# A change to a kernel

A Trainium2 kernel in raw Bass. Each change is traced through the code before it is run; then its result is given, and at the end why.

## The inputs

From the reference program:

~~~python
D_MODEL = 1024
BATCH = 1
SEQ = 1024
DEPTH = 1
DEC_BATCH = 8
DEC_SEQ = 8
PAST_LEN = 1024
PAGE_SIZE = 128
HG_HEADS = 4
HG_DK = 128
HG_DV = 128
HG_KW = HG_HEADS * HG_DK
HG_WIDTH = HG_HEADS * HG_DV
HG_CHUNK = 32
FOX_HEADS = 8
FOX_DH = 64
FOX_WIDTH = FOX_HEADS * FOX_DH
Q_BLOCK = 128
D_FF = 4 * D_MODEL
N_BRANCH = 2
N_MOD = 6
RMS_EPS = 1e-6
SPLIT_SIZES = (HG_KW, HG_KW, HG_WIDTH, HG_WIDTH, FOX_WIDTH, FOX_WIDTH, FOX_WIDTH, FOX_HEADS, N_BRANCH * D_MODEL)
IN_COLS = sum(SPLIT_SIZES)
SPLIT_IDX = [int(i) for i in np.cumsum(SPLIT_SIZES)[:-1]]
kernel_name = "hybrid_hgrn2_fox_adaln_step"
_drawn_inputs = setup_inputs
def setup_inputs(seed: int = 0) -> dict:
    key = jax.random.key(seed)
    ks = jax.random.split(key, 32)
    f32 = jnp.float32
    def nrm(k, shape, scale):
        return jax.random.normal(k, shape, f32) * scale
    n_pages = PAST_LEN // PAGE_SIZE
    n_used = DEC_BATCH * n_pages
    n_phys = n_used + max(1, n_used // 4)
    page_table = jax.random.permutation(ks[0], n_phys)[:n_used].reshape(DEC_BATCH, n_pages).astype(jnp.int32)
    return {
        'x_prompt': nrm(ks[1], (BATCH, SEQ, D_MODEL), 1.0),
        'x_sample': nrm(ks[2], (DEC_BATCH, DEC_SEQ, D_MODEL), 1.0),
        'c_prompt': nrm(ks[3], (BATCH, D_MODEL), 1.0),
        'c_sample': nrm(ks[4], (DEC_BATCH, D_MODEL), 1.0),
        'cache_k': nrm(ks[5], (DEPTH, n_phys, PAGE_SIZE, FOX_HEADS, FOX_DH), 1.0),
        'cache_v': nrm(ks[6], (DEPTH, n_phys, PAGE_SIZE, FOX_HEADS, FOX_DH), 1.0),
        'cache_logf': jax.nn.log_sigmoid(2.0 + nrm(ks[7], (DEPTH, n_phys, PAGE_SIZE, FOX_HEADS), 1.0)),
        'state_hgrn': nrm(ks[8], (DEPTH, DEC_BATCH, HG_HEADS, HG_DK, HG_DV), 0.5),
        'page_table': page_table,
        'ada_w': nrm(ks[9], (DEPTH, D_MODEL, N_MOD * D_MODEL), 0.5 * D_MODEL ** -0.5),
        'ada_b': nrm(ks[10], (DEPTH, N_MOD * D_MODEL), 0.02),
        'norm_mix_pre': 1.0 + nrm(ks[11], (DEPTH, D_MODEL), 0.02),
        'norm_mix_post': 1.0 + nrm(ks[12], (DEPTH, D_MODEL), 0.02),
        'norm_mlp_pre': 1.0 + nrm(ks[13], (DEPTH, D_MODEL), 0.02),
        'norm_mlp_post': 1.0 + nrm(ks[14], (DEPTH, D_MODEL), 0.02),
        'w_in': nrm(ks[15], (DEPTH, D_MODEL, IN_COLS), D_MODEL ** -0.5),
        'hgrn_lower_bounds': nrm(ks[16], (DEPTH + 1, HG_KW), 0.1),
        'hgrn_onorm': 1.0 + nrm(ks[17], (DEPTH, HG_DV), 0.02),
        'fox_b_f': 2.0 + nrm(ks[18], (DEPTH, FOX_HEADS), 0.1),
        'w_br_h': nrm(ks[19], (DEPTH, HG_WIDTH, D_MODEL), HG_WIDTH ** -0.5),
        'w_br_f': nrm(ks[20], (DEPTH, FOX_WIDTH, D_MODEL), FOX_WIDTH ** -0.5),
        'w_out': nrm(ks[21], (DEPTH, D_MODEL, D_MODEL), D_MODEL ** -0.5),
        'w_mlp_up': nrm(ks[22], (DEPTH, D_MODEL, D_FF), D_MODEL ** -0.5),
        'w_mlp_down': nrm(ks[23], (DEPTH, D_FF, D_MODEL), D_FF ** -0.5),
    }
def setup_inputs(seed=0):
    import zlib
    import numpy as np
    out = dict(_drawn_inputs(seed))
    spreads = {}
    factors = {'norm_mix_pre': 2.936,
     'norm_mix_post': 62.491,
     'norm_mlp_pre': 80.337,
     'norm_mlp_post': 113.319,
     'hgrn_onorm': 23.368,
     'cache_v': 2.953,
     'cache_logf': 64.0,
     'cache_k': 3.017}
    for name, (base, spread) in spreads.items():
        noise = np.random.default_rng([zlib.crc32(name.encode()), seed]).standard_normal(out[name].shape)
        drawn = base * np.exp(spread * noise) if base else spread * noise
        out[name] = __import__('jax').numpy.asarray(drawn.astype(out[name].dtype))
    for name, factor in factors.items():
        out[name] = (out[name] * factor).astype(out[name].dtype)
    return out
~~~

## The kernel

This version passes the check below. Parts that the changes do not touch are left out, as marked.

~~~python
from contextlib import ExitStack
import concourse.bass as bass
from concourse import mybir
F32 = mybir.dt.float32
F32R = mybir.dt.float32r
BF16 = mybir.dt.bfloat16
I32 = mybir.dt.int32
ALU = mybir.AluOpType
ACT = mybir.ActivationFunctionType
AX = mybir.AxisListType.X
P = 128
NEG = -1e30
EPS = 1e-6
HG_CHUNK = 32
def build_layer(nc, x_prompt, x_sample, c_prompt, c_sample, cache_k, cache_v, cache_logf, state_hgrn, page_table,
                ada_w, ada_b, norm_mix_pre, norm_mix_post, norm_mlp_pre, norm_mlp_post, w_in, hgrn_lower_bounds,
                hgrn_onorm, fox_b_f, w_br_h, w_br_f, w_out, w_mlp_up, w_mlp_down,
                y_prompt, y_sample, k_prompt, v_prompt, logf_prompt, s_prompt, k_sample, v_sample, logf_sample,
                s_sample):
    _, L, D = x_prompt.shape
    NB, LS, _ = x_sample.shape
    TS = NB * LS
    T = L + TS
    KD = D // P
    NT = L // P
    _, NPHYS, PAGE, FH, DH = cache_k.shape
    NPG = page_table.shape[1]
    PAST = NPG * PAGE
    HH, DK, DV = state_hgrn.shape[2:]
    HW, FW = HH * DK, FH * DH
    FF = w_mlp_up.shape[2]
    NM = ada_w.shape[2] // P
    NC = 1 + NB
    G = FW // P
    CP = P // HG_CHUNK
    NCH = L // HG_CHUNK
    NM1 = 2 * KD
    MB = 512
    NMB = FF // MB
    UT = MB // P
    assert (L, D, TS, PAGE, DK, DV, DH, KD, G, HH) == (1024, 1024, 64, P, P, P, 64, 8, 4, 4)
    O_HQ, O_HF, O_HI, O_HG = 0, HW, 2 * HW, 3 * HW
    O_FQ, O_FK, O_FV = 4 * HW, 4 * HW + FW, 4 * HW + 2 * FW
    O_FF = O_FV + FW
    O_MG = O_FF + FH
# ... lines 46 to 48 left out
    NV = V_L1 + HH
    U_FF, U_FOX, U_HG = 0, 1, 1 + 3 * G
    U_MG = U_HG + 4 * HH
    U_OUT = U_MG + 2 * KD
    U_MLP = U_OUT + KD
# ... lines 54 to 66 left out
    ck_v = cache_k[0].rearrange("g p h d -> g p (h d)")
    cv_v = cache_v[0].rearrange("g p h d -> g p (h d)")
    cl_v = cache_logf[0]
    x1_dram = nc.dram_tensor("x1_scratch", [P, KD, T], F32, kind="Internal").ap()
    with ExitStack() as ctx:
        def sb(name, shape, dt=F32):
            return ctx.enter_context(nc.sbuf_tensor(name, shape, dt))
        def sem(name):
            return ctx.enter_context(nc.semaphore(name))
# ... lines 76 to 78 left out
        ident = sb("ident", [P, P])
# ... lines 80 to 91 left out
        reset = sb("reset", [P, T])
# ... lines 93 to 107 left out
        v_new, k_new_tok = new_tok[0:TS, :], new_tok[TS:2 * TS, :]
        nmax, sums, rinv = sb("nmax", [P, 2]), sb("sums", [P, 16]), sb("rinv", [P, 2])
        pages = sb("pages", [1, NB * NPG], I32)
        with nc.sbuf_tensor("mix", [P, G + HH, T], F32) as mix:
            pass
        u_hi, u_lo = sb("u_hi", [P, UT, T], F32R), sb("u_lo", [P, UT, T], F32R)
        WORK = 15360
        work = sb("work", [P, WORK])
        def cut(at, *shape, rows=P):
            n = 1
            for s in shape:
                n *= s
            assert at + n <= WORK
            v = work[0:rows, at:at + n]
            if len(shape) == 2:
                v = v.rearrange("p (a b) -> p a b", b=shape[1])
            if len(shape) == 3:
                v = v.rearrange("p (a b c) -> p a b c", b=shape[1], c=shape[2])
            return v
        psum = ctx.enter_context(nc.psum_tensor("psum", [P, 8 * 512], F32))
        def bank(i, a=0, b=512, rows=P):
            return psum[0:rows, 512 * i + a:512 * i + b]
        SIDE = (T - 512) // 2
        PIECES = [(0, SIDE), (SIDE, SIDE + 512), (SIDE + 512, T)]
        def acc(slot):
            return psum[:, 1536 * slot + 512 - SIDE:1536 * slot + 512 - SIDE + T]
# ... lines 134 to 137 left out
        vecs_landed, pages_landed, past_logf_landed, x_landed, xs_landed = map(
            sem, ("vecs_landed", "pages_landed", "past_logf_landed", "x_landed", "xs_landed"))
        consts_ready, dve_consts_ready = sem("consts_ready"), sem("dve_consts_ready")
        ada_landed = [sem(f"ada_landed{i}") for i in range(3)]
        ada_used, vecs_tr, vecs_copied, c_ready, mod_ready, mod_done = map(
            sem, ("ada_used", "vecs_tr", "vecs_copied", "c_ready", "mod_ready", "mod_done"))
        x_sumsq, x_ms, x_rstd, x_scaled, h_tr, h_raw, h_split = map(
            sem, ("x_sumsq", "x_ms", "x_rstd", "x_scaled", "h_tr", "h_raw", "h_split"))
# ... lines 146 to 152 left out
        sk_landed, sv_landed, sq_ready, sk_tr, sk_copied_dve, sk_copied_act, ss_ready, smax_ready, sexp_ready = map(
            sem, ("sk_landed", "sv_landed", "sq_ready", "sk_tr", "sk_copied_dve", "sk_copied_act", "ss_ready",
                  "smax_ready", "sexp_ready"))
        sp_ready, sp_tr, spt_ready, spv_done, so_copied, s_scores_done = map(
            sem, ("sp_ready", "sp_tr", "spt_ready", "spv_done", "so_copied", "s_scores_done"))
        sig_ready, f_ready, g_ready, b_ready, eb_ready, hg_ops, hv_tr, hv_copied, hkd_tr, hkd_copied = map(
            sem, ("sig_ready", "f_ready", "g_ready", "b_ready", "eb_ready", "hg_ops", "hv_tr", "hv_copied", "hkd_tr",
                  "hkd_copied"))
# ... lines 161 to 180 left out
        order = ("pe", "act", "dve", "pool")
        passed = {e: sem(f"waits_passed_{e}") for e in order + ("sp",)}
        def past_waits(eng, me):
            eng.sem_inc(passed[me], 1)
        def phase_end(eng, me, k, wait=True):
            eng.drain().then_inc(done_of[me], 1)
            if not wait:
                return
            for o in order:
                if o != me:
                    eng.wait_ge(done_of[o], k)
        def split_hi(act, n, slot, landed):
            act.wait_ge(raw_landed[slot], landed)
            if not (isinstance(n, int) and n < 2):
                act.wait_ge(unit_done, n - 1)
            nc.scalar.activation(w_hi[:, slot, :], w_raw[:, slot, :], ACT.Copy).then_inc(w_hi_ready, 1)
        def split_lo(dve, n, slot):
            dve.wait_ge(w_hi_ready, n + 1)
            nc.vector.tensor_sub(w_lo[:, slot, :], w_raw[:, slot, :], w_hi[:, slot, :].bitcast(F32))\
                .then_inc(w_lo_ready, 1)
        def number(base, per, it, j):
            return base + j + per * it, (base + j) % 2, 16 * ((base + j) // 2 + 1) + 16 * (per // 2) * it
        def project(pe, n, slot, acc_no=None, acc_slot=None, acc_free=False, parts_ready=None):
            acc_no, acc_slot = (n, slot) if acc_no is None else (acc_no, acc_slot)
            hi, lo = h_hi, h_lo
# ... lines 206 to 221 left out
        xs_tile = cut(12288, 1024, rows=TS)
        h_tmp = [cut(13312, 512), cut(13824, 512)]
        junk = cut(14336, 1024)
        mix_tail = mix[:, :, :].rearrange("p a b -> p (a b)")[:, NT * 1024:]
        vec_rows, c_rows = cut(13312, P, rows=NV), cut(13312 + P, P, rows=NC * KD)
        xall = mix[:, :, :].rearrange("p a b -> p (a b)")[:, 0:NT * 1024].rearrange("p (t n) -> p t n", n=1024)
        past_lf = mix_tail.rearrange("p (g b h) -> p g b h", b=NB, h=FH)
# ... lines 229 to 240 left out
        sK, sKT, sV = cut(0, NPG, FW), cut(4096, G, PAST), cut(8192, NPG, FW)
        sP = cut(12288, PAST + TS, rows=TS)
        sPT = cut(13376, NPG + 1, TS)
        sQ_room = cut(13376 + 576, G * (TS + 2 * LS))
        sQ = sQ_room[:, 0:G * TS].rearrange("p (g c) -> p g c", c=TS)
        sQ_own = sQ_room.rearrange("p (g c) -> p g c", c=TS + 2 * LS)
        sPick = cut(13376 + 896, TS, rows=TS)
        sNeg = cut(13376 + 960, TS // 2, rows=TS).bitcast(BF16)
        hK, hF, hE, hN, hQ, hV, hS = (cut(T * i, T) for i in range(7))
        hg_at = 7 * T
        hB = cut(hg_at, T)
        v_by_chunk = hV[:, 0:2 * CP * P].rearrange("p (i c v) -> p i c v", c=CP, v=P)
# ... lines 253 to 278 left out
        BR_BANK = (6, 7, 6, 6, 7, 6)
        SUM_BANK = {1: 6, 2: 7, 3: 6}
        def by_batch(ap):
            return ap.rearrange("p (b l) -> p b l", l=LS)
        def per_batch(v, d):
            return v[:, d, 1:NC].unsqueeze(2).broadcast_to([P, NB, LS])
        block = ctx.enter_context(nc.Block())
        @block.sync
        def _(sp):
            def rows(at, n, src):
                sp.dma_start(vec_rows[at:at + n, :], src).then_inc(vecs_landed, 16)
# ... lines 290 to 306 left out
            def load(n, slot, src, width=P):
                if not (isinstance(n, int) and n < 2):
                    sp.wait_ge(w_lo_ready, n - 1)
                    if not isinstance(n, int):
                        past_waits(sp, "sp")
                sp.dma_start(w_raw[:, slot, :].rearrange("p (k n) -> p k n", n=width), src)\
                    .then_inc(raw_landed[slot], 16)
            load(U_FF, 0, w_in_v[:, :, O_FF:O_FF + P])
            for g in range(G):
                for j, off in enumerate((O_FK, O_FV, O_FQ)):
                    n, slot, _ = number(U_FOX, 0, 0, 3 * g + j)
                    load(n, slot, w_in_v[:, :, off + P * g:off + P * g + P])
            def load_heads(first, last):
                for i in range(first, last):
                    h, off = i // 4, (O_HF, O_HQ, O_HI, O_HG)[i % 4]
                    load(U_HG + i, (U_HG + i) % 2, w_in_v[:, :, off + P * h:off + P * h + P])
            def load_pages(page, dst, src, landed):
                for g in range(NPG):
                    sp.dma_start(dst[:, g, :], src[bass.ds(page[g], 1), :, :].rearrange("a p n -> p (a n)"))\
                        .then_inc(landed, 16)
            def page_numbers(b):
                return [sp.value_load(pages[0:1, bass.ds(b * NPG + g, 1)], min_val=0, max_val=NPHYS - 1)
                        for g in range(NPG)]
            load_heads(0, 2)
            sp.wait_ge(pages_landed, 16)
            page = page_numbers(0)
            for e in order:
                sp.wait_ge(done_of[e], 3)
            load_pages(page, sK, ck_v, sk_landed)
            load_pages(page, sV, cv_v, sv_landed)
            with sp.Fori(1, NB) as b:
                page = page_numbers(b)
                sp.wait_ge(sk_tr, 8 * b)
                past_waits(sp, "sp")
                load_pages(page, sK, ck_v, sk_landed)
                sp.wait_ge(spv_done, b)
                past_waits(sp, "sp")
                load_pages(page, sV, cv_v, sv_landed)
            load_heads(2, 4 * HH)
            with sp.Fori(0, KD // 2) as it:
                for dd in range(2):
                    for j in range(2):
# ... lines 349 to 361 left out
            for d in range(KD):
                sp.wait_ge(fin_copied, d + 1)
                sp.dma_start(yp_v[:, :, P * d:P * d + P], out_tok[d % 2][:, 0:NT, :]).then_inc(fin_stored[d % 2], 16)
                sp.dma_start(ys_v[:, P * d:P * d + P], out_tok[d % 2][0:TS, NT, :]).then_inc(fin_stored[d % 2], 16)
            for i in range(2):
                sp.wait_ge(fin_stored[i], 16 * KD)
        @block.gpsimd
        def _(pool):
# ... lines 370 to 385 left out
            pool.affine_select(out=causal_neg[:, :], in_=causal_neg[:, :], compare_op=ALU.is_ge, fill=NEG, base=0,
                               pattern=[[-1, P]], channel_multiplier=1)
            def keep(ap, base, pattern, mul, fill):
                pool.affine_select(out=ap, in_=ap, compare_op=ALU.is_ge, fill=fill, base=base, pattern=pattern,
                                   channel_multiplier=mul)
            def chunks_only(ap, n, c):
                v = ap.rearrange("p (a b) -> p a b", b=c)
                keep(ap, 0, [[1, n]], -1, 0.0)
                pool.drain()
                keep(v, 0, [[-c, n // c], [0, c]], 1, 0.0)
                pool.drain()
# ... lines 397 to 411 left out
            pool.drain().then_inc(consts_ready, 1)
            pool.dma_start(pages[:, :], page_table.rearrange("(a b) g -> a (b g)", a=1)).then_inc(pages_landed, 16)
            pool.wait_ge(x_ms, 1)
            nc.gpsimd.tensor_tensor(stat[:, :], stat[:, :], half[:, :], ALU.pow).then_inc(x_rstd, 1)
            pool.wait_ge(pages_landed, 16)
            with pool.Fori(0, NB) as b:
                for g in range(NPG):
                    page = pool.value_load(pages[0:1, bass.ds(b * NPG + g, 1)], min_val=0, max_val=NPHYS - 1)
                    pool.dma_start(past_lf[:, g, bass.ds(b, 1), :].rearrange("p a h -> p (a h)"), cl_v[bass.ds(page, 1), :, :].rearrange("a p h -> p (a h)"))\
                        .then_inc(past_logf_landed, 16)
            phase_end(pool, "pool", 1)
            phase_end(pool, "pool", 2)
            pool.memset(scan_ones, 1.0).then_inc(ones_set, 1)
            pool.wait_ge(lf_ready, 1)
            for b in range(NB):
                pool.dma_start(d_past[FH * b:FH * b + FH, PAST:PAST + LS], lf_T[:, L + LS * b:L + LS * b + LS])\
                    .then_inc(lf_new_moved, 16)
# ... lines 429 to 435 left out
                    pool.wait_ge(tok_copied, 6 * g + 6)
                    pool.dma_start(kp_v[:, :, bass.ds(g * P, P)], f_ktok).then_inc(kv_stored, 16)
                    pool.dma_start(vp_v[:, :, bass.ds(g * P, P)], f_vtok).then_inc(kv_stored, 16)
            pool.dma_start(k_sample[0].rearrange("b l h d -> (b l) (h d)"), k_new_tok[:, :]).then_inc(stored, 16)
            pool.dma_start(v_sample[0].rearrange("b l h d -> (b l) (h d)"), v_new[:, :]).then_inc(stored, 16)
            pool.wait_ge(kv_stored, 32 * G)
            pool.wait_ge(lf_out_copied, 1)
# ... lines 443 to 460 left out
            with pool.Fori(0, HH) as h:
                pool.dma_start(s_states, state_hgrn[0, :, bass.ds(h, 1), :, :].rearrange("b a k v -> k b (a v)"))\
                    .then_inc(s0_landed, 16)
                pool.wait_ge(hv_tr, h + 1)
                past_waits(pool, "pool")
                pool.memset(hV[:, 0:2 * CP * P], 0.0)
                pool.drain()
# ... lines 468 to 488 left out
            def load_br(d, slot):
                v = br_raw[slot].rearrange("p (k n) -> p k n", n=P)
                pool.dma_start(v[:, 0:HH, :], w_bh_v[:, :, bass.ds(d * P, P)]).then_inc(br_landed[slot], 16)
                pool.dma_start(v[:, HH:HH + G, :], w_bf_v[:, :, bass.ds(d * P, P)]).then_inc(br_landed[slot], 16)
# ... lines 493 to 506 left out
            def rstd(k):
                pool.wait_ge(ms_ready, k)
                nc.gpsimd.tensor_tensor(stat[:, :], stat[:, :], half[:, :], ALU.pow).then_inc(rstd_ready, 1)
# ... lines 510 to 527 left out
            def load_x1(d):
                pool.dma_start(x1b[d % 2], x1_dram[:, d, :]).then_inc(x1_back[d % 2], 16)
# ... lines 530 to 535 left out
        def _(act):
            copy, ACTIVATE = nc.scalar.copy, nc.scalar.activation
            def hi(base, per, it, j):
                n, slot, landed = number(base, per, it, j)
                split_hi(act, n, slot, landed)
# ... lines 541 to 543 left out
            act.wait_ge(vecs_tr, 1)
            ACTIVATE(vec[:, :], bank(6, 0, NV), ACT.Copy).then_inc(vecs_copied, 1)
            ACTIVATE(c_act[:, :], bank(7, 0, NC * KD), ACT.Silu).then_inc(c_ready, 1)
            act.wait_ge(x_landed, 16 * NT)
            act.wait_ge(xs_landed, 16)
# ... lines 549 to 551 left out
                act.drain()
            ACTIVATE(junk[0:TS, :], xs_tile, ACT.Square, accum_out=stat[0:TS, NT:NT + 1])
            act.drain().then_inc(x_sumsq, 1)
            act.wait_ge(mod_done, 1)
            ACTIVATE(lb[:, :], lb_diff[:, :], ACT.Sigmoid)
            ACTIVATE(omlb[:, :], lb_diff[:, :], ACT.Sigmoid, scale=-1.0)
            phase_end(act, "act", 1)
            split_hi(act, 0, 0, 16)
            split_hi(act, 1, 1, 16)
            for i in range(2 * KD):
# ... lines 562 to 566 left out
                act.drain()
                ACTIVATE(h_hi[:, d, 512 * half_no:512 * half_no + 512], h_tmp[i % 2], ACT.Copy).then_inc(h_raw, 1)
            phase_end(act, "act", 2)
            act.wait_ge(unit_done, 1)
# ... lines 571 to 612 left out
            def odd_keys(b):
                for i in range(4):
                    act.wait_ge(sk_tr, 8 * b + (2 * i + 2))
                    ACTIVATE(sKT[:, i, 512:1024], bank(5), ACT.Copy).then_inc(sk_copied_act, 1)
            def sample(b, last=False):
                act.wait_ge(smax_ready, b + 1)
                ACTIVATE(sP, psum[0:TS, 0:PAST + TS], ACT.Exp, bias=nmax[0:TS, 0:1], accum_out=sums[0:TS, 0:1])
                act.drain().then_inc(sexp_ready, 1)
                if not last:
                    odd_keys(b + 1)
# ... lines 623 to 677 left out
            def norm_rows(k):
                act.wait_ge(rb_ready, k)
                ACTIVATE(rb, psum[:, 0:T], ACT.Copy).then_inc(rb_copied, 1)
# ... lines 681 to 693 left out
            def squares(d):
                act.wait_ge(down_free, KD * (NMB - 1) + d + 3)
                if d >= 2:
                    act.wait_ge(fin_summed, d - 1)
                ACTIVATE(relu[d % 2], yT[:, d, :], ACT.Square).then_inc(fin_sq, 1)
# ... lines 699 to 735 left out
        def _(dve):
            v = nc.vector
            def lo(base, per, it, j):
                n, slot, _ = number(base, per, it, j)
                split_lo(dve, n, slot)
# ... lines 741 to 758 left out
            def times_norm(dst, row, weight, plus_one):
                w = vec[:, weight:weight + KD].unsqueeze(2).broadcast_to([P, KD, NC])
                v.scalar_tensor_tensor(dst[:, :, :], mod[:, row * KD:row * KD + KD, :], 1.0 if plus_one else 0.0, w,
                                       ALU.add, ALU.mult)
# ... lines 763 to 799 left out
            with dve.Fori(0, G // 2) as it:
                for gg in range(2):
# ... lines 802 to 813 left out
                    for a in range(18):
# ... lines 815 to 828 left out
                        if o >= 0:
# ... lines 830 to 833 left out
                            v.tensor_scalar(f_otok[:, o % NT, c:c + DH], bank(6 + o % 2, 0, DH),
                                            rinv[:, o % 2:o % 2 + 1], None, ALU.mult).then_inc(o_ready, 1)
                    dve.wait_ge(kv_stored, 32 * g + 32)
            dve.wait_ge(lf_tr, 1)
# ... lines 838 to 845 left out
            def queries(b):
                for i in range(2):
                    v.tensor_copy(sQ_own[64 * i:64 * i + 64, :, LS * i:LS * i + LS],
                                  q_new[64 * i:64 * i + 64, :, bass.ds(b * LS, LS)])
                v.tensor_copy(sPick, neg_pick_s[:, bass.ds(b, 1), :].rearrange("p a c -> p (a c)"))
                v.tensor_copy(sNeg, new_neg[:, bass.ds(b, 1), :].rearrange("p a k -> p (a k)"))
                dve.drain().then_inc(sq_ready, 1)
            def even_keys(b):
                for i in range(4):
                    dve.wait_ge(sk_tr, 8 * b + (2 * i + 1))
                    v.tensor_copy(sKT[:, i, 0:512], bank(4)).then_inc(sk_copied_dve, 1)
            def sample(b, last=False):
                dve.wait_ge(ss_ready, b + 1)
                v.tensor_reduce(nmax[0:TS, 0:1], psum[0:TS, 0:PAST + TS], axis=AX, op=ALU.max, negate=True)\
                    .then_inc(smax_ready, 1)
                if not last:
                    queries(b + 1)
                    even_keys(b + 1)
                dve.wait_ge(sexp_ready, b + 1)
                v.reciprocal(rinv[0:TS, 0:1], sums[0:TS, 0:1])
                dve.drain()
                v.tensor_scalar(sP, sP, rinv[0:TS, 0:1], None, ALU.mult).then_inc(sp_ready, 1)
                dve.wait_ge(sp_tr, b + 1)
                v.tensor_copy(sPT[:, 0:NPG, :].rearrange("p a b -> p (a b)"), bank(3))
                v.tensor_copy(sPT[0:TS, NPG, :], bank(6, 0, TS, rows=TS)).then_inc(spt_ready, 1)
                dve.wait_ge(spv_done, b + 1)
                for i in range(2):
                    copied = v.tensor_copy(
                        mix[64 * i:64 * i + 64, 0:G, bass.ds(b * LS + L, LS)],
                        bank(7, 0, 16 * G)[64 * i:64 * i + 64, :].rearrange("p (g c) -> p g c", c=16)
                        [:, :, LS * i:LS * i + LS])
                copied.then_inc(so_copied, 1)
            queries(0)
            even_keys(0)
            with dve.Fori(0, NB - 1) as b:
                sample(b)
            sample(NB - 1, last=True)
            phase_end(dve, "dve", 4)
            def chunk_ends(ap, c):
                e = ap.rearrange("p (n c) -> p n c", c=c)[:, :, c - 1:c]
                return e.broadcast_to([P, ap.shape[1] // c, c])
            dve.wait_ge(hg_zeroed, 1)
            with dve.Fori(0, HH) as h:
# ... lines 889 to 896 left out
                dve.wait_ge(g_ready, h + 1)
                v.tensor_tensor_scan(hB, reset[:, :], hF, 0.0, ALU.mult, ALU.add).then_inc(b_ready, 1)
                lo(U_HG, 4, h, 3)
                dve.wait_ge(eb_ready, h + 1)
# ... lines 901 to 967 left out
                    def ada_tile(m):
                        dve.wait_ge(ada_used, 8 * it + (NM1 // 4 + 4 * dd + m + 1))
                        at = 8 * it + (NM1 + 4 * dd + m)
                        v.tensor_tensor(mod[:, bass.ds(at, 1), :].rearrange("p a c -> p (a c)"),
                                        bank((6, 7, 7, 7)[m], 0, NC), vec[:, bass.ds(at, 1)].broadcast_to([P, NC]),
                                        ALU.add).then_inc(ada_rest_read, 1)
                    def branch(first):
                        for i in range(first, first + 3):
                            a, b = PIECES[i % 3]
                            dve.wait_ge(br_ready, 6 * d + i + 1)
                            v.tensor_mul(dst[:, a:b] if i < 3 else br_tmp[:, a:b], bank(BR_BANK[i], 0, b - a),
                                         (gate_h if i < 3 else gate_f)[:, a:b]).then_inc(br_read, 1)
# ... lines 980 to 1000 left out
            def mean_square(k):
                b = SUM_BANK[k]
                dve.wait_ge(ss_tr, k)
                v.tensor_scalar(stat[:, 0:NT], bank(b, 0, NT), 1.0 / D, EPS, ALU.mult, ALU.add)
                v.tensor_scalar(stat[0:TS, NT:NT + 1], bank(b, NT, NT + 1, rows=TS), 1.0 / D, EPS, ALU.mult, ALU.add)
                dve.drain().then_inc(ms_ready, 1)
            def scaled(dst, y, m, d):
                v.scalar_tensor_tensor(dst[:, 0:L], y[:, 0:L], m[:, d, 0:1], rb[:, 0:L], ALU.mult, ALU.mult)
                v.tensor_mul(dst[:, L:T], y[:, L:T], rb[:, L:T])
                dve.drain()
                v.tensor_tensor(by_batch(dst[:, L:T]), by_batch(dst[:, L:T]), per_batch(m, d), ALU.mult)
                dve.drain()
# ... lines 1013 to 1039 left out
            def mlp_block(it, last=False):
                for j in range(UT):
                    lo(U_MLP, 2 * UT, it, j + 1)
                    dve.wait_ge(relu_ready, UT * it + j + 1)
                    v.tensor_mul(usq, relu[j % 2], relu[j % 2])
                    dve.drain()
                    dve.wait_ge(u_hi_ready, UT * it + j + 1)
                    v.tensor_sub(u_lo[:, j, :], usq, u_hi[:, j, :].bitcast(F32))
                    dve.drain().then_inc(u_lo_ready, 1)
                for j in range(UT):
                    if not (last and j == UT - 1):
                        lo(U_MLP, 2 * UT, it, UT + j + 1)
# ... lines 1052 to 1063 left out
        def _(pe):
# ... lines 1065 to 1067 left out
            tr(bank(6, 0, NV), vec_rows[:, :], ident[0:NV, 0:NV])
            tr(bank(7, 0, NC * KD), c_rows[:, :], ident[0:NC * KD, 0:NC * KD]).then_inc(vecs_tr, 1)
            tr(bank(4, 0, LS, rows=TS), not_after[:, :, :].rearrange("p h q -> p (h q)"), ident[0:LS, 0:LS])\
                .then_inc(vecs_tr, 1)
            pe.wait_ge(c_ready, 1)
            c_cols = c_act[:, :].rearrange("p (c k) -> p k c", k=KD)
            for i in range(NM1 // 4):
                pe.wait_ge(ada_landed[i % 3], 16 * (i // 3) + 16)
                w = ada_ring[i % 3].rearrange("p (k n) -> p k n", n=512)
                for m in range(4):
                    for k in range(KD):
                        last = mm(bank(5, (4 * i + m) * NC, (4 * i + m) * NC + NC), w[:, k, P * m:P * m + P],
                                  c_cols[:, k, :], start=(k == 0), stop=(k == KD - 1))
                last.then_inc(ada_used, 1)
            pe.drain().then_inc(mod_ready, 1)
            phase_end(pe, "pe", 1)
            for d in range(KD):
                last = tr(bank(2, TS * d, TS * d + TS), xs_tile[:, P * d:P * d + P], ident[0:TS, 0:TS])
# ... lines 1086 to 1095 left out
            with pe.Fori(0, G // 2) as it:
                for gg in range(2):
# ... lines 1098 to 1101 left out
                    pe.wait_ge(acc_read, 6 * it + (U_FOX + 3 * gg + 3))
                    def four(src, dst, first):
                        for t in range(4):
                            last = tr(bank(dst, P * t, P * t + P), src[:, P * (first + t):P * (first + t) + P],
                                      ident[:, :])
                        last.then_inc(tok_tr, 1)
                    four(fvT, 2, 0)
                    four(fvT, 5, 4)
                    tr(bank(6, 0, P, rows=TS), fvT[:, L:T], ident[:, :]).then_inc(tok_tr, 1)
                    four(fkT, 7, 0)
                    pe.wait_ge(tok_copied, 6 * g + 3)
# ... lines 1113 to 1166 left out
                    pe.wait_ge(o_copied, 2 * g + 2)
            pe.wait_ge(past_logf_landed, 16 * NB * NPG)
            for g in range(NPG):
                tr(psum[0:TS, 1536 + P * g:1536 + P * g + P],
# ... lines 1171 to 1178 left out
            def keys(b):
                pe.wait_ge(sk_landed, 16 * NPG * b + 16 * NPG)
                for i in range(8):
                    if i >= 2:
                        pe.wait_ge(*((sk_copied_dve, 4 * b + i // 2), (sk_copied_act, 4 * b + i // 2))[i % 2])
                    for t in range(4):
                        last = tr(bank(4 + i % 2, P * t, P * t + P),
                                  sK[:, 4 * (i % 2) + t, P * (i // 2):P * (i // 2) + P], ident[:, :])
                    last.then_inc(sk_tr, 1)
            def sample(b, last_one=False):
                pe.wait_ge(sk_copied_dve, 4 * b + 4)
                pe.wait_ge(sk_copied_act, 4 * b + 4)
                pe.wait_ge(sq_ready, b + 1)
                new = psum[0:TS, PAST:PAST + TS]
                for c in range(2):
                    for g in range(G):
                        mm(bank(c, rows=TS), sQ[:, g, :], sKT[:, g, 512 * c:512 * c + 512], start=(g == 0), stop=False)
                    mm(bank(c, rows=TS), sPick, d_past[:, 512 * c:512 * c + 512], start=False, stop=True)
                for g in range(G):
                    mm(new, sQ[:, g, :], k_new[:, g, :], start=(g == 0), stop=False)
                mm(new, ident_b[0:TS, 0:TS], sNeg, start=False, stop=False)
                mm(new, sPick, d_past[:, PAST:PAST + LS].unsqueeze(1).broadcast_to([TS, NB, LS]), start=False,
                   stop=True).then_inc(ss_ready, 1)
                if not last_one:
                    keys(b + 1)
                pe.wait_ge(sp_ready, b + 1)
                past_waits(pe, "pe")
                for t in range(NPG):
                    tr(bank(3, TS * t, TS * t + TS), sP[:, P * t:P * t + P], ident[0:TS, 0:TS])
                tr(bank(6, 0, TS, rows=TS), sP[:, PAST:PAST + TS], ident[0:TS, 0:TS]).then_inc(sp_tr, 1)
                pe.wait_ge(spt_ready, b + 1)
                pe.wait_ge(sv_landed, 16 * NPG * b + 16 * NPG)
                for g in range(G):
                    out = bank(7, 16 * g, 16 * g + 16)
                    for t in range(NPG):
                        mm(out, sV[:, t, P * g:P * g + P], sPT[:, t, 16 * g:16 * g + 16], start=(t == 0), stop=False)
                    last = mm(out, v_new[:, P * g:P * g + P], sPT[0:TS, NPG, 16 * g:16 * g + 16], start=False,
                              stop=True)
                last.then_inc(spv_done, 1)
                pe.wait_ge(so_copied, b + 1)
            keys(0)
            with pe.Fori(0, NB - 1) as b:
                sample(b)
            sample(NB - 1, last_one=True)
            phase_end(pe, "pe", 4)
            pe.wait_ge(hg_zeroed, 1)
            with pe.Fori(0, HH) as h:
                for j in range(4):
# ... lines 1227 to 1229 left out
                for t in range(NT):
                    tr(psum[:, P * t:P * t + P], hV[:, P * t:P * t + P], ident[:, :])
                tr(bank(2, 0, P, rows=TS), hV[:, L:T], ident[:, :]).then_inc(hv_tr, 1)
                pe.wait_ge(hg_ops, 2 * h + 2)
                for t in range(NT):
                    tr(psum[:, 1536 + P * t:1536 + P * t + P], hK[:, P * t:P * t + P], ident[:, :])
                tr(bank(5, 0, P, rows=TS), hK[:, L:T], ident[:, :]).then_inc(hkd_tr, 1)
                pe.wait_ge(hv_copied, h + 1)
                pe.wait_ge(hkd_copied, h + 1)
                for t in range(NT + 1):
                    if t < NT:
                        cols = slice(P * t, P * t + P)
                        if t >= 2:
                            pe.wait_ge(a_masked, (NT + 1) * h + t - 1)
                        mm(bank(2 + t % 2, 0, P), hN[:, cols], hQ[:, cols], start=True, stop=True).then_inc(a_ready, 1)
                        if t >= 2:
                            pe.wait_ge(s_ready, NCH * h + CP * (t - 1))
                        pe.wait_ge(v_spread, NT * h + t + 1)
                        mm(bank(t % 2), h_kdtok[:, t, :], v_by_chunk[:, t % 2, :, :].rearrange("p c v -> p (c v)"),
                           start=True, stop=True).then_inc(ds_ready, 1)
                    e = t - 1
                    if e >= 0:
# ... lines 1252 to 1288 left out
                    def ada_tile(m, gate_after):
                        pe.wait_ge(ada_rest_landed, 64 * d + (16 * m + 16))
                        pe.wait_ge(*gate_after)
                        w = ada_raw.rearrange("p (k n) -> p k n", n=P)
                        for k in range(KD):
                            last = mm(bank((6, 7, 7, 7)[m], 0, NC), w[:, k, :], c_cols[:, k, :], start=(k == 0),
                                      stop=(k == KD - 1))
                        last.then_inc(ada_used, 1)
# ... lines 1297 to 1326 left out
            def clear_sums(k):
                mm(bank(SUM_BANK[k], 0, NT + 1), ident[:, :], zero[:, :], start=True, stop=False,
                   skip_group_check=True)
            def add_sums(k, squares, ready, count, done=None):
                pe.wait_ge(ready, count)
                for t in range(NT + 1):
                    r = P if t < NT else TS
                    last = mm(bank(SUM_BANK[k], t, t + 1, rows=r), squares[:, P * t:P * t + r], ones[:, 0:1],
                              start=False, stop=True, skip_group_check=True)
                if done is not None:
                    last.then_inc(done, 1)
                return last
            def norm_rows(k, last_sum):
                last_sum.then_inc(ss_tr, 1)
                pe.wait_ge(rstd_ready, k)
                for t in range(NT + 1):
                    r = P if t < NT else TS
                    last = mm(psum[:, P * t:P * t + r], stat[0:r, t:t + 1].broadcast_to([r, P]), ident[0:r, 0:r],
                              start=True, stop=True)
                last.then_inc(rb_ready, 1)
# ... lines 1347 to 1422 left out
_INS = ['x_prompt', 'x_sample', 'c_prompt', 'c_sample', 'cache_k', 'cache_v', 'cache_logf', 'state_hgrn', 'page_table',
        'ada_w', 'ada_b', 'norm_mix_pre', 'norm_mix_post', 'norm_mlp_pre', 'norm_mlp_post', 'w_in',
        'hgrn_lower_bounds', 'hgrn_onorm', 'fox_b_f', 'w_br_h', 'w_br_f', 'w_out', 'w_mlp_up', 'w_mlp_down']
def kernel(**inputs):
# ... lines 1427 to 1436 left out
    for name in _INS:
        a = _np.ascontiguousarray(inputs[name])
        arrays[f"in_{name}"] = a
        args.append(nc.dram_tensor(f"in_{name}", a.shape, _mybir.dt.from_np(a.dtype), kind="ExternalInput").ap())
    for i, shape in enumerate(outs):
        args.append(nc.dram_tensor(f"out_{i}", tuple(shape), F32, kind="ExternalOutput").ap())
# ... lines 1443 to 1446 left out
~~~

## The check

Each version is built for the chip and then run in the instruction-level simulator with its race detector on. The run must end, and the outputs must be finite and agree with the reference within bounds. A version can fail by a data race, a semaphore race, a deadlock, NaN or inf, wrong values, a read of memory that it has not written, or a refusal by the build. The simulator fills memory that was never written with NaN and refuses most reads of bytes that still belong to an earlier tile.

## Change 1, to the kernel above

~~~diff
--- before.py
+++ after.py
@@ -139,6 +139,7 @@
             sem, ("vecs_landed", "pages_landed", "past_logf_landed", "x_landed", "xs_landed"))
         consts_ready, dve_consts_ready = sem("consts_ready"), sem("dve_consts_ready")
         ada_landed = [sem(f"ada_landed{i}") for i in range(3)]
+        mod_rows_copied = sem("mod_rows_copied")
         ada_used, vecs_tr, vecs_copied, c_ready, mod_ready, mod_done = map(
             sem, ("ada_used", "vecs_tr", "vecs_copied", "c_ready", "mod_ready", "mod_done"))
         x_sumsq, x_ms, x_rstd, x_scaled, h_tr, h_raw, h_split = map(
@@ -153,8 +154,8 @@
         sk_landed, sv_landed, sq_ready, sk_tr, sk_copied_dve, sk_copied_act, ss_ready, smax_ready, sexp_ready = map(
             sem, ("sk_landed", "sv_landed", "sq_ready", "sk_tr", "sk_copied_dve", "sk_copied_act", "ss_ready",
                   "smax_ready", "sexp_ready"))
-        sp_ready, sp_tr, spt_ready, spv_done, so_copied, s_scores_done = map(
-            sem, ("sp_ready", "sp_tr", "spt_ready", "spv_done", "so_copied", "s_scores_done"))
+        sp_tr, spt_ready, spv_done, so_copied, so_tr = map(
+            sem, ("sp_tr", "spt_ready", "spv_done", "so_copied", "so_tr"))
         sig_ready, f_ready, g_ready, b_ready, eb_ready, hg_ops, hv_tr, hv_copied, hkd_tr, hkd_copied = map(
             sem, ("sig_ready", "f_ready", "g_ready", "b_ready", "eb_ready", "hg_ops", "hv_tr", "hv_copied", "hkd_tr",
                   "hkd_copied"))
@@ -222,6 +223,7 @@
         xs_tile = cut(12288, 1024, rows=TS)
         h_tmp = [cut(13312, 512), cut(13824, 512)]
         junk = cut(14336, 1024)
+        mod_rows = [reset[0:NC, 512 * i:512 * i + 512] for i in range(2)]
         mix_tail = mix[:, :, :].rearrange("p a b -> p (a b)")[:, NT * 1024:]
         vec_rows, c_rows = cut(13312, P, rows=NV), cut(13312 + P, P, rows=NC * KD)
         xall = mix[:, :, :].rearrange("p a b -> p (a b)")[:, 0:NT * 1024].rearrange("p (t n) -> p t n", n=1024)
@@ -246,6 +248,7 @@
         sQ_own = sQ_room.rearrange("p (g c) -> p g c", c=TS + 2 * LS)
         sPick = cut(13376 + 896, TS, rows=TS)
         sNeg = cut(13376 + 960, TS // 2, rows=TS).bitcast(BF16)
+        sO = cut(13376 + 992, FW, rows=TS)
         hK, hF, hE, hN, hQ, hV, hS = (cut(T * i, T) for i in range(7))
         hg_at = 7 * T
         hB = cut(hg_at, T)
@@ -334,14 +337,21 @@
                 sp.wait_ge(done_of[e], 3)
             load_pages(page, sK, ck_v, sk_landed)
             load_pages(page, sV, cv_v, sv_landed)
-            with sp.Fori(1, NB) as b:
+            page = page_numbers(1)
+            sp.wait_ge(sk_tr, 8)
+            load_pages(page, sK, ck_v, sk_landed)
+            with sp.Fori(1, NB - 1) as b:
                 page = page_numbers(b)
-                sp.wait_ge(sk_tr, 8 * b)
-                past_waits(sp, "sp")
-                load_pages(page, sK, ck_v, sk_landed)
                 sp.wait_ge(spv_done, b)
                 past_waits(sp, "sp")
                 load_pages(page, sV, cv_v, sv_landed)
+                page = page_numbers(b + 1)
+                sp.wait_ge(sk_tr, 8 * b + 8)
+                past_waits(sp, "sp")
+                load_pages(page, sK, ck_v, sk_landed)
+            page = page_numbers(NB - 1)
+            sp.wait_ge(spv_done, NB - 1)
+            load_pages(page, sV, cv_v, sv_landed)
             load_heads(2, 4 * HH)
             with sp.Fori(0, KD // 2) as it:
                 for dd in range(2):
@@ -413,15 +423,10 @@
             pool.dma_start(pages[:, :], page_table.rearrange("(a b) g -> a (b g)", a=1)).then_inc(pages_landed, 16)
             pool.wait_ge(x_ms, 1)
             nc.gpsimd.tensor_tensor(stat[:, :], stat[:, :], half[:, :], ALU.pow).then_inc(x_rstd, 1)
-            pool.wait_ge(pages_landed, 16)
-            with pool.Fori(0, NB) as b:
-                for g in range(NPG):
-                    page = pool.value_load(pages[0:1, bass.ds(b * NPG + g, 1)], min_val=0, max_val=NPHYS - 1)
-                    pool.dma_start(past_lf[:, g, bass.ds(b, 1), :].rearrange("p a h -> p (a h)"), cl_v[bass.ds(page, 1), :, :].rearrange("a p h -> p (a h)"))\
-                        .then_inc(past_logf_landed, 16)
             phase_end(pool, "pool", 1)
             phase_end(pool, "pool", 2)
             pool.memset(scan_ones, 1.0).then_inc(ones_set, 1)
+            pool.wait_ge(pages_landed, 16)
             pool.wait_ge(lf_ready, 1)
             for b in range(NB):
                 pool.dma_start(d_past[FH * b:FH * b + FH, PAST:PAST + LS], lf_T[:, L + LS * b:L + LS * b + LS])\
@@ -436,6 +441,13 @@
                     pool.wait_ge(tok_copied, 6 * g + 6)
                     pool.dma_start(kp_v[:, :, bass.ds(g * P, P)], f_ktok).then_inc(kv_stored, 16)
                     pool.dma_start(vp_v[:, :, bass.ds(g * P, P)], f_vtok).then_inc(kv_stored, 16)
+                    for i in range(NB // G):
+                        b = (NB // G) * g + i
+                        for j in range(NPG):
+                            page = pool.value_load(pages[0:1, bass.ds(b * NPG + j, 1)], min_val=0, max_val=NPHYS - 1)
+                            pool.dma_start(past_lf[:, j, bass.ds(b, 1), :].rearrange("p a h -> p (a h)"),
+                                           cl_v[bass.ds(page, 1), :, :].rearrange("a p h -> p (a h)"))\
+                                .then_inc(past_logf_landed, 16)
             pool.dma_start(k_sample[0].rearrange("b l h d -> (b l) (h d)"), k_new_tok[:, :]).then_inc(stored, 16)
             pool.dma_start(v_sample[0].rearrange("b l h d -> (b l) (h d)"), v_new[:, :]).then_inc(stored, 16)
             pool.wait_ge(kv_stored, 32 * G)
@@ -552,6 +564,9 @@
                 act.drain()
             ACTIVATE(junk[0:TS, :], xs_tile, ACT.Square, accum_out=stat[0:TS, NT:NT + 1])
             act.drain().then_inc(x_sumsq, 1)
+            for i in range(NM1 // 4):
+                act.wait_ge(ada_used, i + 1)
+                ACTIVATE(mod_rows[i % 2], bank(i, rows=NC), ACT.Copy).then_inc(mod_rows_copied, 1)
             act.wait_ge(mod_done, 1)
             ACTIVATE(lb[:, :], lb_diff[:, :], ACT.Sigmoid)
             ACTIVATE(omlb[:, :], lb_diff[:, :], ACT.Sigmoid, scale=-1.0)
@@ -854,32 +869,43 @@
                 for i in range(4):
                     dve.wait_ge(sk_tr, 8 * b + (2 * i + 1))
                     v.tensor_copy(sKT[:, i, 0:512], bank(4)).then_inc(sk_copied_dve, 1)
-            def sample(b, last=False):
+            def largest(b):
                 dve.wait_ge(ss_ready, b + 1)
                 v.tensor_reduce(nmax[0:TS, 0:1], psum[0:TS, 0:PAST + TS], axis=AX, op=ALU.max, negate=True)\
                     .then_inc(smax_ready, 1)
+            def mixed(b):
+                dve.wait_ge(so_tr, b + 1)
+                for i in range(2):
+                    v.tensor_copy(
+                        mix[64 * i:64 * i + 64, 0:G, bass.ds(b * LS + L, LS)],
+                        diagonal(bank(6, TS, TS + G * TS)[64 * i:64 * i + 64, :], LS * i))
+            def diagonal(ap, at):
+                s = ap[:, at:at + 1]
+                return bass.AP(tensor=s.tensor, offset=s.offset, ap=[s.ap[0], [TS + 2 * LS, G], [1, LS]])
+            def sample(b, first=False, last=False):
                 if not last:
                     queries(b + 1)
                     even_keys(b + 1)
                 dve.wait_ge(sexp_ready, b + 1)
                 v.reciprocal(rinv[0:TS, 0:1], sums[0:TS, 0:1])
-                dve.drain()
-                v.tensor_scalar(sP, sP, rinv[0:TS, 0:1], None, ALU.mult).then_inc(sp_ready, 1)
                 dve.wait_ge(sp_tr, b + 1)
                 v.tensor_copy(sPT[:, 0:NPG, :].rearrange("p a b -> p (a b)"), bank(3))
                 v.tensor_copy(sPT[0:TS, NPG, :], bank(6, 0, TS, rows=TS)).then_inc(spt_ready, 1)
+                if not first:
+                    mixed(b - 1)
+                if not last:
+                    largest(b + 1)
+                dve.drain()
                 dve.wait_ge(spv_done, b + 1)
-                for i in range(2):
-                    copied = v.tensor_copy(
-                        mix[64 * i:64 * i + 64, 0:G, bass.ds(b * LS + L, LS)],
-                        bank(7, 0, 16 * G)[64 * i:64 * i + 64, :].rearrange("p (g c) -> p g c", c=16)
-                        [:, :, LS * i:LS * i + LS])
-                copied.then_inc(so_copied, 1)
+                v.tensor_scalar(sO, bank(7, rows=TS), rinv[0:TS, 0:1], None, ALU.mult).then_inc(so_copied, 1)
             queries(0)
             even_keys(0)
-            with dve.Fori(0, NB - 1) as b:
+            largest(0)
+            sample(0, first=True)
+            with dve.Fori(1, NB - 1) as b:
                 sample(b)
             sample(NB - 1, last=True)
+            mixed(NB - 1)
             phase_end(dve, "dve", 4)
             def chunk_ends(ap, c):
                 e = ap.rearrange("p (n c) -> p n c", c=c)[:, :, c - 1:c]
@@ -1071,14 +1097,20 @@
                 .then_inc(vecs_tr, 1)
             pe.wait_ge(c_ready, 1)
             c_cols = c_act[:, :].rearrange("p (c k) -> p k c", k=KD)
+            def mod_columns(i):
+                pe.wait_ge(mod_rows_copied, i + 1)
+                for m in range(4):
+                    tr(bank(5, (4 * i + m) * NC, (4 * i + m) * NC + NC), mod_rows[i % 2][:, P * m:P * m + P],
+                       ident[0:NC, 0:NC])
             for i in range(NM1 // 4):
                 pe.wait_ge(ada_landed[i % 3], 16 * (i // 3) + 16)
                 w = ada_ring[i % 3].rearrange("p (k n) -> p k n", n=512)
-                for m in range(4):
-                    for k in range(KD):
-                        last = mm(bank(5, (4 * i + m) * NC, (4 * i + m) * NC + NC), w[:, k, P * m:P * m + P],
-                                  c_cols[:, k, :], start=(k == 0), stop=(k == KD - 1))
+                for k in range(KD):
+                    last = mm(bank(i, rows=NC), c_cols[:, k, :], w[:, k, :], start=(k == 0), stop=(k == KD - 1))
                 last.then_inc(ada_used, 1)
+                if i >= 1:
+                    mod_columns(i - 1)
+            mod_columns(NM1 // 4 - 1)
             pe.drain().then_inc(mod_ready, 1)
             phase_end(pe, "pe", 1)
             for d in range(KD):
@@ -1185,7 +1217,7 @@
                         last = tr(bank(4 + i % 2, P * t, P * t + P),
                                   sK[:, 4 * (i % 2) + t, P * (i // 2):P * (i // 2) + P], ident[:, :])
                     last.then_inc(sk_tr, 1)
-            def sample(b, last_one=False):
+            def scores(b):
                 pe.wait_ge(sk_copied_dve, 4 * b + 4)
                 pe.wait_ge(sk_copied_act, 4 * b + 4)
                 pe.wait_ge(sq_ready, b + 1)
@@ -1199,27 +1231,37 @@
                 mm(new, ident_b[0:TS, 0:TS], sNeg, start=False, stop=False)
                 mm(new, sPick, d_past[:, PAST:PAST + LS].unsqueeze(1).broadcast_to([TS, NB, LS]), start=False,
                    stop=True).then_inc(ss_ready, 1)
+            def output_columns(b):
+                pe.wait_ge(so_copied, b + 1)
+                past_waits(pe, "pe")
+                for g in range(G):
+                    last = tr(bank(6, TS + TS * g, TS + TS * g + TS), sO[:, P * g:P * g + P], ident[0:TS, 0:TS])
+                last.then_inc(so_tr, 1)
+            def sample(b, first=False, last_one=False):
                 if not last_one:
                     keys(b + 1)
-                pe.wait_ge(sp_ready, b + 1)
+                pe.wait_ge(sexp_ready, b + 1)
                 past_waits(pe, "pe")
                 for t in range(NPG):
                     tr(bank(3, TS * t, TS * t + TS), sP[:, P * t:P * t + P], ident[0:TS, 0:TS])
-                tr(bank(6, 0, TS, rows=TS), sP[:, PAST:PAST + TS], ident[0:TS, 0:TS]).then_inc(sp_tr, 1)
+                tr(bank(6, 0, TS, rows=TS), sP[:, PAST:PAST + TS], ident[0:TS, 0:TS])
+                if not first:
+                    output_columns(b - 1)
+                pe.drain().then_inc(sp_tr, 1)
+                if not last_one:
+                    scores(b + 1)
                 pe.wait_ge(spt_ready, b + 1)
                 pe.wait_ge(sv_landed, 16 * NPG * b + 16 * NPG)
-                for g in range(G):
-                    out = bank(7, 16 * g, 16 * g + 16)
-                    for t in range(NPG):
-                        mm(out, sV[:, t, P * g:P * g + P], sPT[:, t, 16 * g:16 * g + 16], start=(t == 0), stop=False)
-                    last = mm(out, v_new[:, P * g:P * g + P], sPT[0:TS, NPG, 16 * g:16 * g + 16], start=False,
-                              stop=True)
-                last.then_inc(spv_done, 1)
-                pe.wait_ge(so_copied, b + 1)
+                for t in range(NPG):
+                    mm(bank(7, rows=TS), sPT[:, t, :], sV[:, t, :], start=(t == 0), stop=False)
+                mm(bank(7, rows=TS), sPT[0:TS, NPG, :], v_new[:, :], start=False, stop=True).then_inc(spv_done, 1)
             keys(0)
-            with pe.Fori(0, NB - 1) as b:
+            scores(0)
+            sample(0, first=True)
+            with pe.Fori(1, NB - 1) as b:
                 sample(b)
             sample(NB - 1, last_one=True)
+            output_columns(NB - 1)
             phase_end(pe, "pe", 4)
             pe.wait_ge(hg_zeroed, 1)
             with pe.Fori(0, HH) as h:
~~~

### Trace

1. Hunks in order.
- New semaphore `mod_rows_copied`; `sp_ready` and `s_scores_done` go, `so_tr` comes.
- `mod_rows`: two views `reset[0:9, 0:512]` and `reset[0:9, 512:1024]`.
- `sO = cut(14368, 512, rows=64)` in `work`.
- SP: page loads reordered, K one batch ahead of V, more `page_numbers` calls.
- Pool: `past_lf` loads move from phase 1 into the FOX group loop; the `pages_landed` wait moves.
- ACT: four copies `bank(i, rows=NC)` to `mod_rows[i % 2]`.
- DVE: `largest`, `mixed`, `diagonal`; normalisation moves from `sP` to `sO`.
- PE: ada matmuls into banks 0 to 3, `mod_columns` transposes into bank 5.
- PE: `scores`, `output_columns` (bank 6, columns 64 to 320), PV into `bank(7, rows=TS)`.

2. Does `mod_rows` overwrite live data? `reset` is read in phase 5 by `v.tensor_tensor_scan(hB, reset[:, :], hF, ...)`. ACT now writes partitions 0 to 8, columns 0 to 1023, in phase 1. The lines that fill `reset` are left out. If they are among Pool's constants before `consts_ready`, the scan mask is spoiled and the values are wrong. If they run after phase 4 (before `hg_zeroed`), nothing is harmed. The printed lines do not decide this.

3. `mod_rows` ring. NM1 = 16, so i = 0 to 3. ACT copy i waits `ada_used >= i+1`. Copy 2 rewrites `mod_rows[0]`, which `mod_columns(0)` reads. PE order: mm0, mm1, tr0, mm2 (increments `ada_used` to 3), tr1, mm3 (to 4), tr2, tr3. The Trainium skill, "PSUM — Partial Sum Buffer", states that matmuls start and complete in program order, so tr0 is done at count 3 and tr1 at count 4. ACT reads bank i while PE writes bank i+1 or bank 5, never the same bank. Shapes: output [9, 512] from `c_cols[:, k, :]` [128, 9]; each transpose gives [128, 9]. `ada_used` still ends at 4. No cycle: `x_sumsq` precedes the copies and `mod_done` follows them.

4. `sO` placement. `sNeg` covers 14336 to 14368, and `sO` covers 14368 to 14880, below 15360. `junk` (14336 onward) belongs to phases 1 and 2. Other cuts are left out; the printed phase 4 views do not overlap.

5. SP. K(1) waits `sk_tr >= 8`. Trip b = 1: V(1) after `spv_done >= 1`, K(2) after `sk_tr >= 16`. Trip b = 6: V(6), then K(7) after 56. The tail loads V(7) after `spv_done >= 7`. PE waits `sk_landed >= 128(b+1)`, and K(b+1) is issued only after all transposes of K(b), so no foreign increment fills a count. Cycle test: `keys(2)` in PE `sample(1)` needs K(2), behind `spv_done >= 1` (PE `sample(0)`) and `sk_tr >= 16` (`keys(1)` in `sample(0)`); both come earlier. Register use grows to five call sites of eight loads each; the limit is not printed.

6. Pool. Groups g = 0 to 3 load batches 2g and 2g+1: 64 DMAs, 1024 increments, equal to `16 * NB * NPG`. `past_lf` is `mix` flat 8192 to 8704, which is slot 7, columns 576 to 1088. Printed FOX writes go to slots 0 to 3. `pool.wait_ge(pages_landed, 16)` still precedes every `value_load`.

7. Score banks 0 to 2. PE `scores(1)` follows `pe.wait_ge(sexp_ready, 1)`. ACT increments that after its Exp, which waited `smax_ready`, so both readers of batch 0 are finished. `largest(1)` waits `ss_ready >= 2`.

8. Small statistics. `largest(b+1)` rewrites `nmax` after `dve.wait_ge(sexp_ready, b + 1)`. Exp(b+1) rewrites `sums` after `smax_ready >= b+2`, raised by `largest(b+1)`, which stands behind `reciprocal(b)` in the DVE queue with no drain between them. The reciprocal carries no increment of its own; the order rests on the DVE queue being FIFO, so a report here is possible. `rinv` is read by `tensor_scalar(sO, ...)` after `dve.drain()`. The next reciprocal follows the drain in `queries`, except in the last sample, where only the wait on `sexp_ready >= 8` stands between. That count descends from `largest(7)`, which precedes `tensor_scalar(6)`, so the write after read on `rinv` has queue order only.

9. `sP` and `sPT`. Exp(b+1) needs `largest(b+1)`, which follows `dve.wait_ge(sp_tr, b + 1)`; the transposes reading `sP` are drained by then. `sPT` for b+1 is written after DVE waited `spv_done >= b+1` in sample b. Bank 3 is rewritten after PE waited `spt_ready`.

10. Bank 6 within the loop. In PE `sample(b)` the transpose to columns 0 to 64 and `output_columns(b-1)` both precede `pe.drain().then_inc(sp_tr, 1)`, and DVE reads bank 6 only after that count. Does PE `sample(b+1)` write bank 6 while `mixed(b-1)` reads? PE waits `sexp_ready >= b+2`, from Exp(b+1), from `smax_ready` raised by `largest(b+1)`, which follows `mixed(b-1)` on DVE. For b = 6 the chain gives count 8. The order holds through a later DVE instruction.

11. Bank 6 at the end. DVE `sample(7)`: copies, `mixed(6)`, `dve.drain()`, wait `spv_done >= 8`, `tensor_scalar` raising `so_copied` to 8. PE `output_columns(7)` waits for 8, so `mixed(6)` is complete. `mixed(7)` waits `so_tr >= 8`; `phase_end` drains.

12. Bank 7 and `sO`. PV(b+1) comes after `output_columns(b)`, which waits `so_copied >= b+1`; this replaces the removed trailing wait. `sO` is rewritten for b+1 after `spv_done >= b+2`, raised by a matmul behind the transposes that read it. One accumulation group fills [64, 512], with `start` on t = 0.

13. `sQ`, `sKT`. `queries(b+1)` rewrites `sQ` while `scores(b)` must be done: `largest(b)` waited `ss_ready >= b+1` earlier on DVE, for b = 0 through `largest(0)`. ACT `odd_keys(b+1)` follows `smax_ready >= b+1`. `scores(b+1)` waits copies `4b+8`. Progress: PE `keys(1)` needs `even_keys(1)` and `odd_keys(1)`; ACT reaches the latter after `largest(0)`, so it runs.

14. `diagonal`. Row of `sP` for head 2g+i, token l is 16g+8i+l. Transpose g puts it at column 64+64g+16g+8i+l = 64+80g+8i+l, matching step 80 and start 8i. Largest column: 64+240+15 = 319, inside the written 64 to 320. Dim 0 is kept from the slice, and later steps stay inside the row. Each row is scaled by its own `rinv`, the same product as before. The operand is one PSUM input with an SBUF scalar, legal on DVE.

15. Removed `s_scores_done`: no printed use and no hunk removes one, so it was unused.

16. Weighing. No printed line gives a fault on every schedule. Possible ones: register pressure at build, the unseen fill of `reset`, and the orders of steps 8 and 10 that rest on DVE queue order. The riskiest new access is PE writing bank 6 against `mixed`, closed by `pe.wait_ge(sexp_ready, b + 1)` in the loop and `pe.wait_ge(so_copied, b + 1)` at the end. The forecast is a pass, with moderate confidence.

Verdict before the run: it passes the check (chance of passing: 62 in 100).

### Result

The version failed with a data race.

~~~text
RaceCondition: Single-core race (core 0)
WRITE(rinv) without proper synchronization with prior op READ(rinv) which is DVE instruction #455, but this WRITE is only synchronized with DVE instructions through #454.
Prior Instruction I-4111 : DVE TensorScalarPtr wait:S[spv_done]>=R[DVE_tmp_4037] out=[dt.float32@work_set+14368:[[15360, 64], [1, 512]]] in=[dt.float32@psum_set+3584:[[4096, 64], [1, 512]], dt.float32@rinv_set:[[2, 64], [1, 1]]] op0=AluOpType.mult reverse0=False op1=AluOpType.bypass reverse1=False apply_transpose=False is_tensor_scalar_addr=False is_scalar_tensor_tensor=False is_tensor_tensor_scan=False negate_second_output=False  update:S[so_copied]++1
Current Instruction I-4115 : DVE Reciprocal wait:S[sexp_ready]>=8 out=[dt.float32@rinv_set:[[2, 64], [1, 1]]] in=[dt.float32@sums_set:[[16, 64], [1, 1]]] 
~~~

## Trying a fix

Step 8 found this: DVE #455 is `tensor_scalar(sO, ...)` of sample 6 reading `rinv`; I-4115 is the last sample's `reciprocal`, its `sexp_ready` >= 8 reaching only #454, likely `largest(7)`. The repair can supply the drain that `queries` gives every other sample before its `reciprocal`.

~~~diff
--- before.py
+++ after.py
@@ -887,4 +887,6 @@
                     queries(b + 1)
                     even_keys(b + 1)
+                else:
+                    dve.drain()
                 dve.wait_ge(sexp_ready, b + 1)
                 v.reciprocal(rinv[0:TS, 0:1], sums[0:TS, 0:1])
~~~

The drain follows `tensor_scalar(sO, ...)` of sample 6 and precedes the last `reciprocal`, so the read of `rinv` has ended. It waits on no other engine and changes no count, so no cycle arises. The remaining bank 6 and `sO` orders hold by semaphores. The main risk is one that this race may have hidden: `mod_rows` lies in `reset`, which phase 5 scans and whose fill is left out. Chance of passing: 80 in 100.

The patched version passed the check.

The pass confirms that the missing order on `rinv` was what the check refused, and that the fill of `reset`, feared in the forecast, left the outputs within bounds; the patched version was not run on a chip. The patch cures the fault with one drain, in the last sample only. It gives up no more than DVE starting the final sample's waits before `tensor_scalar(sO, ...)` of sample 6 ends. The printed code shows no other place to mend.

## Why change 1 failed

The check does not count queue order alone as synchronisation between two DVE instructions: a rewrite needs a drain after the last reader, or a wait that descends from an increment made by that reader or by a later DVE compute instruction. Before the change, the read of `rinv` in `tensor_scalar(sP, ...)` raised `sp_ready`, and `dve.wait_ge(sp_tr, b + 1)` covered it in the same sample.

The Trainium skill, "VectorE: DVE Perf Modes", reports measured stale reads for same-engine read-after-write. This pair is a write after a read, so harm on a chip is unsettled.

The trace in hindsight. Step 8 reached the exact pair: "except in the last sample, where only the wait on `sexp_ready >= 8` stands between ... so the write after read on `rinv` has queue order only." It then went no further, and step 16 filed it among "Possible ones" and named bank 6 the riskiest access. What stayed unsettled was whether DVE FIFO order counts as synchronisation. The printed code warns against relying on it: the kernel puts `dve.drain()` or a semaphore between dependent DVE instructions. The gap exists on every schedule, so step 16's "No printed line gives a fault on every schedule" was false. Step 16 also lumped this pair with `sums` and bank 6. Those differ, since a semaphore raised by a later DVE instruction covers them, and both orders stand in the patched version, which passed. No count raised by or after the read in sample 6 reaches the last `reciprocal`.

To carry over. When a loop's last trip is peeled and skips a block, list the drains and waits that go with it, and check that each same-engine rewrite of a tile still stands behind a drain issued after the previous trip's last reader, or waits on an increment made by that reader or by a later compute instruction of its engine.
